# Gated MLP, state-space mixer and Strassen-Winograd feed-forward layer

A Trainium2 kernel in Tile, and a series of changes to it. Each change is traced through the code, then its result is given.

The kernel projects normalised tokens with `w_in`, runs a gMLP branch and a grouped state-space branch, merges them with gates, applies `w_out`, and ends with a squared-ReLU feed-forward part. In the projections and the feed-forward part each fp32 operand is split into a high and a low F32R part, and three matmuls per K tile (two in `sample`) add the products in PSUM. The feed-forward matmuls use seven Strassen-Winograd products per block; `up_pass` writes its results to `rc_d` and `rs_d`, and the loop over `plan` reads them back and finishes each row with `final`. ScalarE evacuates PSUM and evaluates functions, VectorE and GpSimd do the arithmetic, and DMAs stage weights and DRAM scratch. Tiles come from tagged rings such as `wk` (four slots) and `acc` (five slots), and the scheduler adds the waits that the tile accesses need.

## The inputs

The reference program's inputs, by name, type and shape:

~~~text
x_prompt: float32 [1, 1024, 1024]
x_sample: float32 [1, 64, 1024]
cache_conv: float32 [1, 1, 3, 3072]
state_ssm: float32 [1, 1, 32, 64, 128]
pre_mix_w: float32 [1, 1024]
w_in: float32 [1, 1024, 9248]
gmlp_ln_w: float32 [1, 1024]
gmlp_ln_b: float32 [1, 1024]
gmlp_ws: float32 [1, 8, 128, 128]
gmlp_bs: float32 [1, 8, 128]
conv_w: float32 [1, 4, 3072]
conv_b: float32 [1, 3072]
dt_bias: float32 [1, 32]
a_log: float32 [1, 32]
d_skip: float32 [1, 32]
ssm_norm_w: float32 [1, 2048]
w_branch_a: float32 [1, 1024, 1024]
w_branch_b: float32 [1, 2048, 1024]
w_out: float32 [1, 1024, 1024]
post_mix_w: float32 [1, 1024]
pre_ffn_w: float32 [1, 1024]
w_up: float32 [1, 1024, 4096]
w_down: float32 [1, 4096, 1024]
post_ffn_w: float32 [1, 1024]
~~~

## The kernel

This version passes the check below. Parts that the changes do not touch are left out, as marked.

~~~python
import numpy as np
from contextlib import ExitStack
import concourse.bass as bass
import concourse.tile as tile
from concourse import bacc, bass_utils, mybir
from concourse.masks import make_identity
F32 = mybir.dt.float32
F32R = mybir.dt.float32r
AF = mybir.ActivationFunctionType
ALU = mybir.AluOpType
PSUM = bass.MemoryType.PSUM
DRAM = bass.MemoryType.DRAM
P = 128
D = 1024
KD = D // P
NP_TOK = 1024
NS_TOK = 64
T = NP_TOK + NS_TOK
TT = [(0, 384), (384, 384), (768, 320)]
NT = 9
ROWS = [128] * 8 + [64]
H = 32
G = 4
HG = 8
HD = 64
FF = 4096
CW = 4
CD = 3072
OFF_U, OFF_V, OFF_Z, OFF_X, OFF_DT, OFF_GA, OFF_GB = 0, 1024, 2048, 4096, 7168, 7200, 8224
EPS = 1e-6
TQ = 272
SLOT = 3 * 4 * TQ
LP = [384, 384, 323]
BIG = 3.0e38
GC = 0.7978845608028654
GA3 = 0.044715
def conv_off(i):
    return (i % 3) * P if i < 8 else 259
def program(tc, a):
# ... lines 40 to 42 left out
    with ctx:
        const = ctx.enter_context(tc.tile_pool(name="const", bufs=1))
        dram = ctx.enter_context(tc.tile_pool(name="dram", bufs=1, space=DRAM))
        mm = ctx.enter_context(tc.tile_pool(name="mm", bufs=3, space=PSUM))
        tpp = ctx.enter_context(tc.tile_pool(name="tpp", bufs=2, space=PSUM))
        poolA = ctx.enter_context(tc.tile_pool(name="poolA", bufs=1))
        wpool = ctx.enter_context(tc.tile_pool(name="wpool", bufs=1))
        ctx2 = ctx.enter_context(ExitStack())
        gt = ctx2.enter_context(tc.tile_pool(name="gt", bufs=1))
        poolA2 = ctx2.enter_context(tc.tile_pool(name="poolA2", bufs=1))
        gates_d = dram.tile([16, P, T], F32, name="gates_d")
        ob_d = dram.tile([G, P, 4, T], F32, name="ob_d")
        z_d = dram.tile([T, 2 * D], F32, name="z_d")
        v_d = dram.tile([NT * P, D], F32, name="v_d")
        x1_d = dram.tile([T, D], F32, name="x1_d")
        ac_d = dram.tile([H, NT, P], F32, name="ac_d")
        rc_d = dram.tile([7, 16, P, 2, TQ], F32, name="rc_d")
        rs_d = dram.tile([16, P, 2, 64], F32, name="rs_d")
        ident = const.tile([P, P], F32, name="ident")
        make_identity(nc, ident)
        pw = const.tile([P, 1], F32, name="pw")
        v.memset(pw, -0.5)
        def split(src, hi, lo, lo_eng=None):
            s.activation(hi, src, AF.Copy)
            (lo_eng or v).tensor_tensor(out=lo, in0=src, in1=hi, op=ALU.subtract)
        def wunit(src, shape, lo_eng=None, pool=None):
            pool, nb = pool or (wpool, 4)
            m = shape[0] * shape[1]
            raw = wpool.tile([P, 1024], F32, tag="raw", bufs=2, name="raw")
            r3 = raw[:, :m].rearrange("p (a b) -> p a b", a=shape[0])
            nc.sync.dma_start(out=r3, in_=src)
            hi = pool.tile([P, 1024], F32R, tag="wh", bufs=nb, name="wh")[:, :m]
            lo = pool.tile([P, 1024], F32R, tag="wl", bufs=nb, name="wl")[:, :m]
            split(raw[:, :m], hi, lo, lo_eng)
            return (hi.rearrange("p (a b) -> p a b", a=shape[0]),
                    lo.rearrange("p (a b) -> p a b", a=shape[0]))
        def wT(w, c0, k0=0, lo_eng=None):
            src = w[k0 * P:(k0 + 8) * P, c0:c0 + P].rearrange("(k p) n -> p k n", p=P)
            return wunit(src, (8, P), lo_eng)
        def wM_gen(w, c0, lo_eng=None, pool=None):
            pool = pool or [None] * 4
            for j in range(4):
                src = w[j * 256:(j + 1) * 256, c0:c0 + 512].rearrange("(k p) n -> p k n", p=P)
                yield wunit(src, (2, 512), lo_eng, pool[j])
        def wM(*args, **kw):
            return list(wM_gen(*args, **kw))
        def proj_T(w, act, t):
            n = TT[t][1]
            ps = mm.tile([P, 512], F32, tag="mm", name="ps")
            hh, hl = act[t]
            wh, wl = w
            for k in range(8):
                pe.matmul(ps[:, :n], wh[:, k, :], hh[:, k, :n], start=(k == 0), stop=False)
                pe.matmul(ps[:, :n], wh[:, k, :], hl[:, k, :n], start=False, stop=False)
                pe.matmul(ps[:, :n], wl[:, k, :], hh[:, k, :n], start=False, stop=(k == 7))
            return ps
        def proj_M(ws, act, i):
            R = ROWS[i]
            t, o = i // 3, (i % 3) * P
            ps = mm.tile([P, 512], F32, tag="mm", name="ps")
            hh, hl = act[t]
            for k in range(8):
                wh, wl = ws[k // 2]
                kk = k % 2
                pe.matmul(ps[:R, :], hh[:, k, o:o + R], wh[:, kk, :], start=(k == 0), stop=False)
                pe.matmul(ps[:R, :], hh[:, k, o:o + R], wl[:, kk, :], start=False, stop=False)
                pe.matmul(ps[:R, :], hl[:, k, o:o + R], wh[:, kk, :], start=False, stop=(k == 7))
            return ps
        def rsq(pool, ss, R, n, eps, w=1):
            r = pool.tile([P, w], F32, tag="rs", bufs=4, name="rs")
            g.tensor_scalar(out=r[:R], in0=ss[:R], scalar1=1.0 / n, scalar2=eps,
                            op0=ALU.mult, op1=ALU.add)
            g.tensor_tensor(out=r[:R], in0=r[:R], in1=pw[:R], op=ALU.pow)
            return r
        def big(pool, t, shape, dt, name):
# ... lines 118 to 120 left out
            if t < 2:
                x = pool.tile([P, SLOT], dt, tag="s384", bufs=4, name=name)
            else:
                pool = poolA2 if pool is poolA else pool
                x = pool.tile([P, 8 * 320], dt, tag="s320", bufs=2, name=name)
# ... lines 126 to 131 left out
        def act_tiles(pool, pre):
            res = []
            for t, (o, n) in enumerate(TT):
                res.append(tuple(big(pool, t, [P, 8, n], F32R, f"{pre}{x}{t}") for x in "hl"))
            return res
        def to_T(xn, R, dst, o):
            for half in range(2):
                tp = tpp.tile([P, 4, P], F32, tag="tp", name="tp")
                for q in range(4):
                    k = half * 4 + q
                    pe.transpose(tp[:, q, :R], xn[:R, k * P:(k + 1) * P], ident[:R, :R])
                hi = dst[0][:, half * 4:half * 4 + 4, o:o + R]
                lo = dst[1][:, half * 4:half * 4 + 4, o:o + R]
                s.activation(hi, tp[:, :, :R], AF.Copy)
                v.tensor_tensor(out=lo, in0=tp[:, :, :R], in1=hi, op=ALU.subtract)
        def x_rows(i):
            return a["x_prompt"][0, i * P:(i + 1) * P, :] if i < 8 else a["x_sample"][0]
        def bcast(dst, row):
            nc.sync.dma_start(out=dst, in_=row.partition_broadcast(P))
        w_in = a["w_in"][0]
        def gelu2(ps, R, n, pool):
            m = 512 if n == 512 else 384
            q = pool.tile([P, m], F32, tag="gq", bufs=2, name="gq")
            h = pool.tile([P, m], F32, tag="gh", bufs=2 if n == 512 else 6, name="gh")
            s.activation(q[:R, :n], ps[:R, :n], AF.Square)
            g.tensor_scalar(out=q[:R, :n], in0=q[:R, :n], scalar1=GC * GA3, scalar2=GC, op0=ALU.mult, op1=ALU.add)
            v.tensor_tensor(out=q[:R, :n], in0=ps[:R, :n], in1=q[:R, :n], op=ALU.mult)
            s.activation(h[:R, :n], q[:R, :n], AF.Tanh)
            return h
        def v_part():
            with tc.tile_pool(name="vp", bufs=1, side="right") as vp:
                lnw = vp.tile([P, D], F32, name="lnw")
                lnb = vp.tile([P, D], F32, name="lnb")
                bcast(lnw, a["gmlp_ln_w"][0])
                bcast(lnb, a["gmlp_ln_b"][0])
                vst = [vp.tile([P, D], F32, tag="vst", bufs=NT, name="vst") for _ in range(NT)]
                for half in range(2):
                    ws = wM(w_in, OFF_V + half * 512, pool=None if half == 0 else [(vp, 3)] * 3 + [None])
                    for i in range(NT):
                        R = ROWS[i]
# ... lines 172 to 178 left out
                        mu = vp.tile([P, 1], F32, tag="mu", bufs=4, name="mu")
# ... lines 180 to 182 left out
                        ss = vp.tile([P, 1], F32, tag="ss", bufs=4, name="ss")
                        jk = vp.tile([P, D], F32, tag="jk", bufs=1, name="jk")
# ... lines 185 to 191 left out
        def dt_part(sp, wk):
            tri = wk.tile([P, P], F32, name="tri")
# ... lines 194 to 196 left out
            ones = wk.tile([P, P], F32, name="ones")
            v.memset(ones, 1.0)
            dtb = wk.tile([P, 2, H], F32, name="dtb")
            bcast(dtb[:, 0, :], a["dt_bias"][0])
            bcast(dtb[:, 1, :], a["a_log"][0])
            dtT = wk.tile([H, T], F32, name="dtT")
            wdr = wk.tile([P, 8, H], F32, name="wdr")
            wdh = wk.tile([P, 8, H], F32R, name="wdh")
            wdl = wk.tile([P, 8, H], F32R, name="wdl")
            nc.sync.dma_start(out=wdr, in_=w_in[:, OFF_DT:OFF_DT + H].rearrange("(k p) n -> p k n", p=P))
            split(wdr, wdh, wdl)
            for t, (o, n) in enumerate(TT):
                ps = mm.tile([P, 512], F32, tag="mm", name="ps")
# ... lines 210 to 216 left out
            tp = tpp.tile([P, NT, H], F32, tag="tp", name="tp")
            for i in range(NT):
                R = ROWS[i]
# ... lines 220 to 223 left out
            e1, u1, d1, q1 = (wk.tile([P, NT, H], F32, name=n) for n in ("e1", "u1", "d1", "q1"))
# ... lines 225 to 243 left out
            ps = mm.tile([P, NT, H], F32, tag="mm", name="ps")
            pe.matmul(ps, tri, q1, start=True, stop=True)
            v.tensor_copy(pcum, ps)
            ps2 = mm.tile([P, NT, H], F32, tag="mm", name="ps")
# ... lines 248 to 253 left out
            acT = wk.tile([H, NT, P], F32, name="acT")
            for b in range(3):
                tp = tpp.tile([P, 4, P], F32, tag="tp", name="tp")
# ... lines 257 to 262 left out
        dp = ssdctx.enter_context(tc.tile_pool(name="dp", bufs=1, side="right"))
        dtv = dp.tile([P, NT, H], F32, name="dtv")
        pcum = dp.tile([P, NT, H], F32, name="pcum")
        toend = dp.tile([P, NT, H], F32, name="toend")
        eac = dp.tile([P, NT, H], F32, name="eac")
        elast = dp.tile([P, NT, H], F32, name="elast")
        with tc.tile_pool(name="p0", bufs=1, side="right") as p0:
            pmw = p0.tile([P, D], F32, name="pmw")
            xns = {}
            def first(i):
                if i >= NT:
                    return
                R = ROWS[i]
                xt = p0.tile([P, D], F32, tag="xt", bufs=2, name="xt")
# ... lines 277 to 279 left out
                xn = p0.tile([P, D], F32, tag="xn", bufs=2, name="xn")
                ss = p0.tile([P, 1], F32, tag="ss", bufs=4, name="ss")
# ... lines 282 to 286 left out
            def first_T(i):
                if i < NT:
                    to_T(xns.pop(i), ROWS[i], hT[i // 3], (i % 3) * P)
            def z_tile(ws, gi, i):
                R = ROWS[i]
                pz = proj_M(ws, hT, i)
                sz = p0.tile([P, 512], F32, tag="sz", bufs=3, name="sz")
                s.activation(sz[:R], pz[:R], AF.Tanh, scale=0.5)
                v.scalar_tensor_tensor(out=sz[:R], in0=sz[:R], scalar=1.0, in1=pz[:R], op0=ALU.add, op1=ALU.mult)
                g.dma_start(out=z_d[i * P:i * P + R, gi * 512:(gi + 1) * 512], in_=sz[:R])
# ... lines 297 to 319 left out
        def gate_gen():
            for c in range(16):
                w = wT(w_in, OFF_GA + c * P, lo_eng=g)
                for t, (o, n) in enumerate(TT):
                    ps = proj_T(w, hT, t)
                    gtt = gt.tile([P, 384], F32, tag="gt", bufs=2, name="gtt")
                    s.activation(gtt[:, :n], ps[:, :n], AF.Tanh, scale=0.5)
                    s.dma_start(out=gates_d[c][:, o:o + n], in_=gtt[:, :n])
                    yield
# ... lines 329 to 333 left out
        with tc.tile_pool(name="ssd", bufs=1, side="right") as sp, \
                tc.tile_pool(name="sdp", bufs=1, space=PSUM) as sdp:
            cw = sp.tile([P, 120], F32, name="cw")
            cst = sp.tile([P, 2, 3, 24], F32, name="cst")
            hist = sp.tile([P, 3, 24], F32, name="hist")
            dskip = sp.tile([P, H], F32, name="dskip")
            bcast(dskip, a["d_skip"][0])
            crow = sp.tile([P, 4, P], F32, tag="bc", bufs=4, name="crow")
# ... lines 342 to 344 left out
            tp = tpp.tile([P, 4, P], F32, tag="tp", name="tp")
# ... lines 346 to 349 left out
            def xbc_chunk(c, out):
                w = first_w.pop() if first_w else wT(w_in, OFF_X + c * P)
                prev = None
                for t, (o, n) in enumerate(TT):
                    L = LP[t]
                    raw = sp.tile([P, 387], F32, tag="raw", bufs=3, name="raw")
# ... lines 356 to 369 left out
                    acc = sp.tile([P, 384], F32, tag="acc", bufs=2, name="acc")
# ... lines 371 to 378 left out
            def tok_major(th, t, dst):
                tp = tpp.tile([P, 4, P], F32, tag="tp", name="tp")
                for j in range(3):
                    R, o = ROWS[t * 3 + j], conv_off(t * 3 + j)
                    pe.transpose(tp[:R, j, :], th[:, o:o + R], ident)
                if t < 2:
                    s.activation(dst, tp[:, 0:3, :], AF.Copy)
                else:
                    s.activation(dst[:, 0:2, :], tp[:, 0:2, :], AF.Copy)
                    s.activation(dst[:64, 2, :], tp[:64, 2, :], AF.Copy)
            def state_T(src4, dst):
                tp = tpp.tile([P, 4, P], F32, tag="tp", name="tp")
                for q in range(4):
                    pe.transpose(tp[:, q, :], src4[:, q, :], ident)
                v.tensor_copy(dst, tp)
            def hbc(x, R):
                return x.unsqueeze(2).to_broadcast([R, HG, HD])
            for gi in range(G):
                hs = gi * HG
                h4 = slice(hs, hs + HG)
                snw = sp.tile([P, 512], F32, tag="snw", bufs=1, name="snw")
# ... lines 400 to 402 left out
                def lag(n):
                    while len(todo) > n:
                        tok_major(*todo.pop(0))
                for t, th in xbc_chunk(16 + gi, lambda t: sp.tile([P, 384], F32, tag="BT", bufs=3, name="BT")):
                    BT.append(th)
                    bt = sp.tile([P, 3, P], F32, tag="btok", bufs=3, name="btok")
                    todo.append((th, t, bt))
                    btok.append(bt)
                for t, th in xbc_chunk(20 + gi, lambda t: sp.tile([P, 384], F32, tag="CT", bufs=3, name="CT")):
                    CT.append(th)
                    lag(2)
                for t in range(3):
                    xs.append(sp.tile([P, 3, 512], F32, tag="xs", bufs=3, name="xs"))
                for q in range(4):
                    for t, th in xbc_chunk(gi * 4 + q, lambda t: sp.tile([P, 384], F32, tag="th", bufs=3, name="th")):
# ... lines 418 to 422 left out
                def stage_a(i):
# ... lines 424 to 426 left out
                    if i == 8:
                        s4 = sp.tile([P, 4, P], F32, tag="s4", bufs=1, name="s4")
                        nc.sync.dma_start(out=s4, in_=a["state_ssm"][0, 0, h4].rearrange("h p n -> (h p) n").rearrange("(q p) n -> p q n", p=P))
                        d["S"] = sp.tile([P, 512], F32, tag="S", bufs=2, name="S")
                        state_T(s4, d["S"].rearrange("p (q n) -> p q n", q=4))
                    d["sz"] = sz = sp.tile([P, 512], F32, tag="sz", bufs=2, name="sz")
                    nc.sync.dma_start(out=sz[:R], in_=z_d[tok:tok + R, gi * 512:(gi + 1) * 512])
                    cb = sdp.tile([P, P], F32, tag="cb", bufs=1, name="cb")
# ... lines 435 to 437 left out
                    for b in range(2):
                        h0 = hs + b * 4
                        bc = sp.tile([P, 4, P], F32, tag="bc", bufs=4, name="bc")
# ... lines 441 to 448 left out
                    d["xdt"] = xdt = sp.tile([P, HG, HD], F32, tag="xdt", bufs=2, name="xdt")
                    g.tensor_tensor(out=xdt[:R], in0=x3[:R], in1=hbc(dtv[:R, i, h4], R), op=ALU.mult)
                    d["xd2"] = xd2 = sp.tile([P, HG, HD], F32, tag="xd2", bufs=1, name="xd2")
                    g.tensor_tensor(out=xd2[:R], in0=xdt[:R], in1=hbc(toend[:R, i, h4], R), op=ALU.mult)
                    g.tensor_tensor(out=x3[:R], in0=x3[:R], in1=hbc(dskip[:R, h4], R), op=ALU.mult)
                def stage_b(i, S):
# ... lines 455 to 457 left out
                    if i == 8:
                        S = d["S"]
                    yd = sdp.tile([P, 512], F32, tag="yd", bufs=1, name="yd")
                    for hh in range(HG):
                        pe.matmul(yd[:R, hh * HD:(hh + 1) * HD], d["bc"][hh // 4][:R, hh % 4, :R], xdt[:R, hh, :], start=True, stop=True)
                    d["y"] = y = sp.tile([P, 512], F32, tag="y", bufs=3, name="y")
                    y3 = y.rearrange("p (h d) -> p h d", h=HG)
                    if i != 0:
                        yo = sdp.tile([P, 512], F32, tag="yo", bufs=1, name="yo")
                        pe.matmul(yo[:R], CT[t][:, o:o + R], S, start=True, stop=True)
                    sn = tpp.tile([P, 512], F32, tag="tp", name="tp")
                    pe.matmul(sn, btok[t][:R, i % 3, :], d["xd2"][:R].rearrange("p h d -> p (h d)"), start=True, stop=True)
                    Sn = sp.tile([P, 512], F32, tag="S", bufs=2, name="S")
# ... lines 471 to 483 left out
                    ss = sp.tile([P, 1], F32, tag="ss", bufs=4, name="ss")
# ... lines 485 to 488 left out
                def stage_c(i):
                    R, tok = ROWS[i], i * P
                    d = st.pop(i)
                    y = d["y"]
                    tp = tpp.tile([P, 4, P], F32, tag="tp", name="tp")
                    for q in range(4):
                        pe.transpose(tp[:, q, :R], y[:R, q * P:(q + 1) * P], ident[:R, :R])
                    ob = sp.tile([P, 4, P], F32, tag="ob", bufs=2, name="ob")
                    s.activation(ob[:, :, :R], tp[:, :, :R], AF.Copy)
                    s.dma_start(out=ob_d[gi][:, :, tok:tok + R], in_=ob[:, :, :R])
                def state_out(i, Sx):
                    s4 = sp.tile([P, 4, P], F32, tag="s4", bufs=1, name="s4")
                    state_T(Sx.rearrange("p (q n) -> p q n", q=4), s4)
                    dst = a["new_ssm_prompt"] if i == 7 else a["new_ssm_sample"]
                    g.dma_start(out=dst[0, 0, h4].rearrange("h p n -> (h p) n").rearrange("(q p) n -> p q n", p=P), in_=s4)
                S = None
                for k in range(NT + 2):
# ... lines 506 to 509 left out
                    if 1 <= k <= NT:
                        i = order[k - 1]
                        S = stage_b(i, S)
# ... lines 513 to 520 left out
            for b, dst in enumerate((a["new_conv_prompt"], a["new_conv_sample"])):
                tp = tpp.tile([P, 4, P], F32, tag="tp", name="tp")
                pe.transpose(tp[:72, 0, :], cst[:, b].rearrange("p w c -> p (w c)"), ident)
                cro = sp.tile([P, P], F32, tag="sz", bufs=2, name="cro")
# ... lines 525 to 528 left out
        poolB = bctx.enter_context(tc.tile_pool(name="poolB", bufs=1, side="right"))
        oa = act_tiles(poolB, "oa")
        with tc.tile_pool(name="up", bufs=1, side="right") as up, \
                tc.tile_pool(name="spp", bufs=2, space=PSUM) as spp:
            def u_chunk(c):
                w = u_w.pop(0) if u_w else wT(w_in, OFF_U + c * P, lo_eng=g)
                us = []
                for t, (o, n) in enumerate(TT):
                    ps = proj_T(w, hT, t)
                    h = gelu2(ps, P, n, up)
                    v.scalar_tensor_tensor(out=h[:, :n], in0=h[:, :n], scalar=1.0, in1=ps[:, :n], op0=ALU.add, op1=ALU.mult)
                    us.append(h)
                return us
            def spatial(c, us):
                wr = up.tile([P, P], F32, tag="wr", bufs=1, name="wr")
                nc.sync.dma_start(out=wr, in_=a["gmlp_ws"][0, c])
                bs = up.tile([P, P], F32, tag="bs", bufs=2, name="bs")
                bcast(bs, a["gmlp_bs"][0, c])
                vc = up.tile([P, NT, P], F32, tag="vc", bufs=1, name="vc")
# ... lines 548 to 550 left out
                tp = tpp.tile([P, 4, P], F32, tag="tp", name="tp")
                pe.transpose(tp[:, 0, :], wr, ident)
                wt = up.tile([P, P], F32, tag="wt", bufs=2, name="wt")
# ... lines 554 to 556 left out
                for t, (o, n) in enumerate(TT):
                    sm = spp.tile([P, 512], F32, tag="sm", name="sm")
                    for j in range(3):
                        i = t * 3 + j
                        R = ROWS[i]
                        pe.matmul(sm[:, j * P:j * P + R], vc[:R, i, :], wt[:R, :R], start=True, stop=True)
                    q = up.tile([P, 384], F32, tag="oo", bufs=2, name="oo")
# ... lines 564 to 580 left out
        def f_tiles(pool, pre, dt):
            return [big(pool, t, [P, 8, n], dt, f"{pre}{t}") for t, (o, n) in enumerate(TT)]
        mg = f_tiles(poolA, "mg", F32)
        bsc = ctx.enter_context(ExitStack())
        bsp = bsc.enter_context(tc.tile_pool(name="bsp", bufs=1, side="right"))
        def load_ob(pool, gi):
            st = bsp.tile([P, 4, T], F32, tag="st", bufs=1, name="st")
            nc.sync.dma_start(out=st, in_=ob_d[gi])
            ts = f_tiles(pool, f"ob{gi}", F32R)
            for t, (o, n) in enumerate(TT):
                split(st[:, :, o:o + n], ts[t][:, 0:4, :], ts[t][:, 4:8, :])
            return ts
        def gate_in(c, t):
            o, n = TT[t]
            gtt = gt.tile([P, 384], F32, tag="gt", bufs=2, name="gtt")
            nc.sync.dma_start(out=gtt[:, :n], in_=gates_d[c][:, o:o + n])
            return gtt
        def gated(gtt, ps, out, n):
            v.scalar_tensor_tensor(out=out, in0=gtt[:, :n], scalar=1.0, in1=ps[:, :n], op0=ALU.add, op1=ALU.mult)
# ... lines 600 to 606 left out
        def proj_b(w, obs, t):
            n = TT[t][1]
            ps = mm.tile([P, 512], F32, tag="mm", name="ps")
# ... lines 610 to 643 left out
        op = ctx.enter_context(tc.tile_pool(name="op", bufs=1, side="right"))
        xp = ctx.enter_context(tc.tile_pool(name="xp", bufs=3, space=PSUM))
        ss0 = op.tile([P, NT], F32, name="ss0")
        sel = op.tile([P, 64], F32, name="sel")
        v.tensor_tensor(out=sel, in0=ident[:, 0:64], in1=ident[:, 64:128], op=ALU.add)
        def k2(name, dt=F32):
            return op.tile([P, 512], dt, tag="acc", bufs=5, name=name)
        def k4(name, dt=F32):
            return op.tile([P, 4 * TQ], dt, tag="wk", bufs=4, name=name)
        def k4x(name, dt=F32):
            return op.tile([P, 1024], dt, tag="xt", bufs=2, name=name)
        def k4p(name, dt=F32):
            return op.tile([P, 1024], dt, tag="pm", bufs=2, name=name)
        hb = [[None] * 2 for _ in range(7)]
        HB_ORDER = [0, 1, 4, 3, 5, 2, 6]
# ... lines 659 to 676 left out
        def put(src, n, tt, c):
            hi, lo = hb_get(n, tt)
            tp = tpp.tile([P, 4, P], F32, tag="tp", name="tp")
            for q in range(4):
                pe.transpose(tp[:, q, :], src[:, q * P:(q + 1) * P], ident)
            s.activation(hi[:, :, c], tp, AF.Copy)
            v.tensor_tensor(out=lo[:, :, c], in0=tp, in1=hi[:, :, c], op=ALU.subtract)
        def pair_even(xa, i):
            tt, c = i // 4, slice((i // 2 % 2) * P, (i // 2 % 2) * P + P)
            put(xa[:, 0:512], 0, tt, c)
            put(xa[:, 512:1024], 1, tt, c)
        def pair_odd(xa, xb, i):
            tt, c = i // 4, slice((i // 2 % 2) * P, (i // 2 % 2) * P + P)
            b12, b22 = xb[:, 0:512], xb[:, 512:1024]
            e1, e4 = xa[:, 0:512], xa[:, 512:1024]
            e3 = k2("e3")
            v.tensor_tensor(out=e1, in0=b12, in1=e1, op=ALU.subtract)
            v.tensor_tensor(out=e3, in0=b22, in1=b12, op=ALU.subtract)
            v.tensor_tensor(out=b12, in0=b22, in1=e1, op=ALU.subtract)
            put(b12, 4, tt, c)
            put(e1, 3, tt, c)
            put(e3, 5, tt, c)
            v.tensor_tensor(out=e4, in0=e4, in1=b12, op=ALU.subtract)
            put(b22, 2, tt, c)
            put(e4, 6, tt, c)
        def sample_ops(xn):
            tp = tpp.tile([P, 8, 64], F32, tag="tp", name="tp")
            for k in range(8):
                pe.transpose(tp[:, k, :], xn[:64, k * P:(k + 1) * P], ident[:64, :64])
            b = k2("sb").rearrange("p (k c) -> p k c", k=8)
            e = k2("se").rearrange("p (k c) -> p k c", k=8)
            s.activation(b, tp, AF.Copy)
            b11, b12, b21, b22 = b[:, 0:4, 0:32], b[:, 0:4, 32:64], b[:, 4:8, 0:32], b[:, 4:8, 32:64]
            e1, e2, e3, e4 = e[:, 0:4, 0:32], e[:, 0:4, 32:64], e[:, 4:8, 0:32], e[:, 4:8, 32:64]
            g.tensor_tensor(out=e1, in0=b12, in1=b11, op=ALU.subtract)
            g.tensor_tensor(out=e3, in0=b22, in1=b12, op=ALU.subtract)
            g.tensor_tensor(out=e2, in0=b22, in1=e1, op=ALU.subtract)
            g.tensor_tensor(out=e4, in0=b21, in1=e2, op=ALU.subtract)
            return {0: b11, 1: b21, 4: e2, 3: e1, 5: e3, 2: b22, 6: e4}
        def sample_put(so, tt):
            for n in HB_ORDER:
                hi, lo = hb_get(n, tt)
                x = so[n][:, :, tt * 16:tt * 16 + 16]
                s.activation(hi[:, :, 256:TQ], x, AF.Copy)
                v.tensor_tensor(out=lo[:, :, 256:TQ], in0=x, in1=hi[:, :, 256:TQ], op=ALU.subtract)
        TN = ("a11", "a12", "s2", "s1", "s3", "s4", "a22")
        TB = (0, 1, 4, 3, 5, 2, 6)
        t12 = []
        fcount = [0]
        def factor(name):
            k = fcount[0] % 10
            fcount[0] += 1
            if k >= 8:
                return k4x(name, F32R)
            return wpool.tile([P, 1024], F32R, tag="wl" if k % 2 else "wh", bufs=4, name=name)
        class UpW:
            def __init__(self, p):
                self.w = {}
                self.raw = []
                for j in range(2):
                    r = k4p("wr") if p % 2 else wpool.tile([P, 1024], F32, tag="raw", bufs=2, name="wr")
                    r = r.rearrange("p (k n) -> p k n", k=4)
                    src = a["w_up"][0][j * 512:(j + 1) * 512, p * 256:(p + 1) * 256]
                    nc.sync.dma_start(out=r, in_=src.rearrange("(k p) n -> p k n", p=P))
                    self.raw.append(r)
                r0, r1 = self.raw
                self.src = dict(a11=r0[:, :, 0:P], a21=r0[:, :, P:256], a12=r1[:, :, 0:P], a22=r1[:, :, P:256])
            def sums(self, k):
                x = self.src
                if k == 0:
                    x["s1"], x["s2"] = (t.rearrange("p (k n) -> p k n", k=4) for t in t12)
                    g.tensor_tensor(out=x["s1"], in0=x["a21"], in1=x["a22"], op=ALU.add)
                    g.tensor_tensor(out=x["s2"], in0=x["s1"], in1=x["a11"], op=ALU.subtract)
                elif k == 1:
                    x["s3"] = x["a21"]
                    g.tensor_tensor(out=x["s3"], in0=x["a11"], in1=x["a21"], op=ALU.subtract)
                else:
                    x["s4"] = x["a12"]
                    g.tensor_tensor(out=x["s4"], in0=x["a12"], in1=x["s2"], op=ALU.subtract)
            def hi(self, j):
                t = factor("wu").rearrange("p (x k n) -> p x k n", x=2, k=4)
                self.w[j] = (t[:, 0], t[:, 1])
                s.activation(t[:, 0], self.src[TN[j]], AF.Copy)
            def lo(self, j):
                h, l = self.w[j]
                v.tensor_tensor(out=l, in0=self.src[TN[j]], in1=h, op=ALU.subtract)
        pmx, pfw = k4p("pmx"), k4p("pfw")
        bcast(pmx, a["post_mix_w"][0])
        bcast(pfw, a["pre_ffn_w"][0])
        acc, xrow, late = {}, {}, []
        def out_row(ws, half, i):
            R = ROWS[i]
            ps = proj_M(ws, mT, i)
            if half == 0:
                acc[i] = k2("acc")
                s.activation(acc[i][:R], ps[:R], AF.Copy)
                s.activation(ps[:R], ps[:R], AF.Square, accum_out=ss0[:R, i:i + 1])
                return
            xt = k4x("xt")
            nc.sync.dma_start(out=xt[:R], in_=x_rows(i))
            wk = xrow[i] = k4("wk")[:, 0:D]
            ss = op.tile([P, 2], F32, tag="ss", bufs=4, name="ss")
            s.activation(wk[:R, 512:], ps[:R], AF.Square, accum_out=ss[:R, 1:2])
            g.tensor_tensor(out=ss[:R, 0:1], in0=ss0[:R, i:i + 1], in1=ss[:R, 1:2], op=ALU.add)
            r = rsq(op, ss[:, 0:1], R, D, 4 * EPS)
            v.scalar_tensor_tensor(out=wk[:R, :512], in0=acc[i][:R], scalar=r[:R], in1=pmx[:R, :512], op0=ALU.mult, op1=ALU.mult)
            v.scalar_tensor_tensor(out=wk[:R, 512:], in0=ps[:R], scalar=r[:R], in1=pmx[:R, 512:], op0=ALU.mult, op1=ALU.mult)
            g.tensor_tensor(out=xt[:R, :384], in0=xt[:R, :384], in1=wk[:R, :384], op=ALU.add)
            v.tensor_tensor(out=xt[:R, 384:], in0=xt[:R, 384:], in1=wk[:R, 384:], op=ALU.add)
            s.dma_start(out=x1_d[i * P:i * P + R, :], in_=xt[:R])
            ss = op.tile([P, 2], F32, tag="ss", bufs=4, name="ss")
            s.activation(wk[:R], xt[:R], AF.Square, accum_out=ss[:R, 0:1])
            r = rsq(op, ss[:, 0:1], R, D, EPS)
            v.scalar_tensor_tensor(out=wk[:R], in0=xt[:R], scalar=r[:R], in1=pfw[:R], op0=ALU.mult, op1=ALU.mult)
        so = None
        def after(i):
# ... lines 793 to 803 left out
        for rows in ((8, 0, 1, 2, 3), (4, 5, 6, 7)):
            for half in range(2):
                ws = wM(a["w_out"][0], half * 512, lo_eng=g)
                for i in rows:
                    out_row(ws, half, i)
                    if late and (half == 0 or len(late) >= 2):
                        after(late.pop(0))
                    if half == 1:
                        late.append(i)
        t12 += [k2("t1"), k2("t2")]
        e012 = [k2(f"ev{x}") for x in range(3)]
        W = {0: UpW(0)}
        W[0].sums(0)
# ... lines 817 to 823 left out
        def up_pass(p, tt, prev):
            w, wn = W[p], W.get(p + 1)
            C = k4("C").rearrange("p (x c) -> p x c", x=4)
            s0, s1, s5 = (x[:, :TQ] for x in e012)
            def prod(j, ps, start=True, chain=True):
                wh, wl = w.w[j]
                bh, bl = hb[TB[j]][tt]
                for k in range(4):
                    pe.matmul(ps, wh[:, k, :], bh[:, k, :], start=start and k == 0, stop=False, skip_group_check=chain)
                    pe.matmul(ps, wh[:, k, :], bl[:, k, :], start=False, stop=False, skip_group_check=chain)
                    pe.matmul(ps, wl[:, k, :], bh[:, k, :], start=False, stop=k == 3, skip_group_check=chain)
            X = xp.tile([P, 512], F32, tag="xp", name="X")[:, :TQ]
            Z = tpp.tile([P, 512], F32, tag="tp", name="Z")[:, :TQ]
            prod(0, X)
            s.activation(s0, X, AF.Copy)
            if wn and tt == 0:
                wn.sums(0)
            if prev:
                prev[0]()
            prod(1, Z, chain=False)
# ... lines 844 to 863 left out
            Y = mm.tile([P, 512], F32, tag="mm", name="Y")[:, :TQ]
# ... lines 865 to 893 left out
            E = k4("E").rearrange("p (x c) -> p x c", x=4)
            def post0():
                s.activation(C[:, 1], X, AF.Relu)
                s.activation(C[:, 0:2], C[:, 0:2], AF.Square)
            def post1():
                v.tensor_tensor(out=E[:, 2], in0=C[:, 3], in1=C[:, 2], op=ALU.subtract)
                v.tensor_tensor(out=E[:, 0], in0=C[:, 2], in1=C[:, 0], op=ALU.subtract)
            def post2():
                v.tensor_tensor(out=E[:, 1], in0=C[:, 3], in1=E[:, 0], op=ALU.subtract)
                v.tensor_tensor(out=E[:, 3], in0=C[:, 1], in1=E[:, 1], op=ALU.subtract)
                nc.sync.dma_start(out=rc_d[0:2, p, :, tt].rearrange("o p c -> p o c"), in_=C[:, 0:2])
                nc.sync.dma_start(out=rc_d[2, p, :, tt], in_=C[:, 3])
                nc.sync.dma_start(out=rc_d[3:7, p, :, tt].rearrange("o p c -> p o c"), in_=E)
                for hh in range(2):
                    nc.sync.dma_start(out=rs_d[p][:, :, hh * 32 + tt * 16:hh * 32 + tt * 16 + 16], in_=C[:, 2 * hh:2 * hh + 2, 256:TQ])
# ... lines 909 to 931 left out
        def piece(name):
            k = pc[0] % 14
            pc[0] += 1
            if k >= 10:
                return k4(name, F32R)[:, :1024]
            fcount[0] = k
            return factor(name)
        def cut(x):
            hi, lo = (piece(n).rearrange("p (q n) -> p q n", q=2) for n in ("dh", "dl"))
            split(x, hi, lo)
            return hi, lo
        def xload(n, b):
            res = []
            for q in range(2):
                t = k4p("xd") if rc[0] % 4 >= 2 else wpool.tile([P, 1024], F32, tag="raw", bufs=2, name="xd")
# ... lines 947 to 953 left out
        def wload(sl, j, l, b):
            src = a["w_down"][0][b * 1024:(b + 1) * 1024, l * 512:(l + 1) * 512]
            nc.sync.dma_start(out=wsl[sl], in_=src.rearrange("(q j p) n -> j p q n", j=2, p=P)[j])
        def wsum(dst, x, y, op_):
            for q in range(2):
                c = slice(2 * q, 2 * q + 2)
                g.tensor_tensor(out=wsl[dst][:, c, :], in0=wsl[x][:, c, :], in1=wsl[y][:, c, :], op=op_)
        def mms(ps, xs_, ws_, m, start, chain):
            for q in range(4):
                xh, xl = (x[:, q % 2, m * P:(m + 1) * P] for x in xs_[q // 2])
                wh, wl = (x[:, q % 2, :] for x in ws_[q // 2])
                pe.matmul(ps, xh, wh, start=start and q == 0, stop=False, skip_group_check=chain)
                pe.matmul(ps, xh, wl, start=False, stop=False, skip_group_check=chain)
                pe.matmul(ps, xl, wh, start=False, stop=q == 3, skip_group_check=chain)
        def sample(ps, xs_, ws_, start, stop):
            for q in range(4):
                wh, wl = (x[:, q % 2, :] for x in ws_[q // 2])
                if q == 0:
                    pe.matmul(ps, xs_[:, q, :], wh, start=start, stop=False)
                pe.matmul(ps[:64], xs_[:, q, 0:64], wl, start=False, stop=False)
                if q > 0:
                    pe.matmul(ps, xs_[:, q, :], wh, start=False, stop=stop and q == 3)
        def add(dst, ps, first):
            if first:
                s.activation(dst, ps, AF.Copy)
            else:
                v.tensor_tensor(out=dst, in0=ps, in1=dst, op=ALU.add)
        xtile = {}
        def x_load(i, slot, o):
            R = ROWS[i]
            xtile[i] = slot[:, o:o + 2, :].rearrange("p a b -> p (a b)")
            nc.sync.dma_start(out=xtile[i][:R], in_=x1_d[i * P:i * P + R, :])
        def final(i, lo_half, hi_half, xt):
            R = ROWS[i]
            ss = op.tile([P, 2], F32, tag="ss", bufs=4, name="ss")
            s.activation(junk[0][:R], hi_half[:R], AF.Square, accum_out=ss[:R, 1:2])
            s.activation(junk[1][:R], lo_half[:R], AF.Square, accum_out=ss[:R, 0:1])
            g.tensor_tensor(out=ss[:R, 0:1], in0=ss[:R, 0:1], in1=ss[:R, 1:2], op=ALU.add)
            r = rsq(op, ss[:, 0:1], R, D, EPS)
            dst = a["y_prompt"][0, i * P:(i + 1) * P, :] if i < 8 else a["y_sample"][0]
            for hf, src in enumerate((lo_half, hi_half)):
                c = slice(hf * 512, hf * 512 + 512)
                v.scalar_tensor_tensor(out=src[:R], in0=src[:R], scalar=r[:R], in1=pf[:R, c], op0=ALU.mult, op1=ALU.mult)
                v.tensor_tensor(out=xt[:R, c], in0=src[:R], in1=xt[:R, c], op=ALU.add)
            nc.sync.dma_start(out=dst, in_=xt[:R])
        S11, S21, S12, S22, SF = 0, 1, 2, 3, 4
        PROD = {"P2": (1, "w21"), "P1": (0, "w11"), "P6": (4, "v2"), "P5": (5, "v1"), "P7": (3, "v3"), "P3": (6, "w22"), "P4": (2, "v4")}
        plan = []
        for b in range(4):
            names = ("P2", "P1", "P6", "P5", "P7", "P3", "P4") if b < 3 else ("P2", "P1", "P6", "P5", "P3", "P7", "P4")
            plan += [(b, n) for n in names]
        slots = {}
# ... lines 1006 to 1010 left out
        def load_x(k):
            if k < len(plan):
                b, n = plan[k]
                raws[k] = xload(PROD[n][0], b)
        def prep(k, x):
            if k >= len(plan):
                return
            b, n = plan[k]
            d = parts.setdefault(k, {})
            if x < 2:
                d["x", x] = cut(raws[k][x])
            else:
                d["w", x - 2] = cut(wsl[slots[b][PROD[n][1]]][:, (x - 2) * 2:(x - 2) * 2 + 2, :])
        def load_w(b, name):
            if b < 4:
                j, l = {"w11": (0, 0), "w12": (0, 1), "w21": (1, 0), "w22": (1, 1)}[name]
                wload(slots[b][name], j, l, b)
        def xs_load(b):
            if b >= 4:
                return None
            raw = k2("xsr").rearrange("p (j q c) -> p j q c", j=2, q=4)
            for j in range(2):
                nc.sync.dma_start(out=raw[:, j], in_=rs_d[b * 4:b * 4 + 4][:, :, j, :].rearrange("q p c -> p q c"))
            return raw
        def xs_prep(raw):
            res = []
            for x in range(3):
                t = k2("xss", F32R).rearrange("p (q c) -> p q c", q=4)
                src = raw[:, min(x, 1)]
                if x == 2:
                    g.tensor_tensor(out=src, in0=raw[:, 1], in1=raw[:, 0], op=ALU.subtract)
                split(src, t[:, :, 0:64], t[:, :, 64:128])
                res.append(t)
            return res
        load_w(0, "w21")
        load_x(0)
        load_w(0, "w11")
# ... lines 1048 to 1052 left out
        xsr = xs_load(0)
        for k, (b, n) in enumerate(plan):
            last = b == 3
            sl = slots[b]
            if n == "P2":
                xss = xs_prep(xsr)
                X = [xp.tile([P, 512], F32, tag="xp", name="X") for _ in range(3)]
                s0 = tpp.tile([P, 512], F32, tag="tp", name="s0")
                X.append(tpp.tile([P, 512], F32, tag="tp", name="X"))
                wsum(sl["v1"], sl["w11"], sl["w12"], ALU.subtract)
            elif n == "P1":
                wsum(sl["v2"], sl["w22"], sl["v1"], ALU.subtract)
            elif n == "P6":
                wsum(sl["v3"], sl["w22"], sl["w12"], ALU.add)
            elif n == "P5":
                wsum(sl["v4"], sl["w21"], sl["v2"], ALU.subtract)
                load_w(b + 1, "w21")
                if last:
                    x_load(0, fin[1], 0)
                    x_load(2, fin[1], 2)
            if n == ("P3" if last else "P7"):
                xsr = xs_load(b + 1)
                s1 = tpp.tile([P, 512], F32, tag="tp", name="s1")
# ... lines 1076 to 1084 left out
            if n == "P4":
                load_w(b + 1, "w12")
                load_w(b + 1, "w22")
            xs_ = [parts[k]["x", q] for q in range(2)]
            ws_ = [parts[k]["w", q] for q in range(2)]
            chained = n in ("P1", "P6", "P7", "P4")
            for m in range(4):
                ps = X[m] if chained else mm.tile([P, 512], F32, tag="mm", name="ps")
                mms(ps, xs_, ws_, m, start=n == "P1" or not chained, chain=chained)
                prep(k + 1, m)
                if n == "P2":
                    add(c11[m], ps, b == 0)
                elif n == "P1":
                    add(c11[m], ps, False)
                elif n == "P6":
                    add(c12[m], ps, b == 0)
                elif n == "P5":
                    add(c12[m], ps, False)
                    add(c22[m], ps, b == 0)
                elif n == "P7":
                    add(c22[m], ps, False)
                    if last:
                        final(2 * m, c11[m], c12[m], xtile[2 * m])
                elif n == "P3":
                    add(c12[m], ps, False)
                else:
                    add(c21[m], ps, b == 0)
                    if last:
                        final(2 * m + 1, c21[m], c22[m], xtile[2 * m + 1])
            if n == "P2":
                sample(s0, xss[1], ws_, True, False)
            elif n == "P1":
                sample(s0, xss[0], ws_, False, True)
                add(accs[0], s0, b == 0)
            elif n in ("P7", "P3"):
                first = (n == "P3") == last
                sample(s1, xss[0 if n == "P7" else 2], ws_, first, not first)
                if not first:
                    add(accs[1], s1, b == 0)
            if last and n == "P7":
                for l in range(2):
                    ps = mm.tile([P, 512], F32, tag="mm", name="ps")
                    pe.matmul(ps[:64], sel, accs[l], start=True, stop=True)
                    v.tensor_copy(accs[l][:64], ps[:64])
                final(8, accs[0], accs[1], xtile[8])
OUTS = [
    ("y_prompt", (1, 1024, 1024)),
# ... lines 1132 to 1138 left out
def kernel(**inputs):
# ... lines 1140 to 1142 left out
    for k, x in arrays.items():
        a[k] = nc.dram_tensor(k, x.shape, mybir.dt.from_np(x.dtype), kind="ExternalInput").ap()
    for k, shape in OUTS:
        a[k] = nc.dram_tensor(k, shape, F32, kind="ExternalOutput").ap()
# ... lines 1147 to 1151 left out
~~~

## The check

Each version is built for the chip and then run in the instruction-level simulator with its race detector on. The run must end, and the outputs must be finite and agree with the reference within bounds. A version can fail by a data race (a PSUM bank conflict among them), a semaphore race, a deadlock, NaN or inf, wrong values, a read of memory that it has not written, or a refusal by the build. The simulator fills memory that was never written with NaN and refuses most reads of bytes that still belong to an earlier tile. Tile gives a tile its slot at its first write; tiles of one tag take their slots in the order in which the code first writes them, while other ready work may be reordered; a deadlock over slots is found when the kernel is built.

## Change 1, to the kernel above

~~~diff
--- before.py
+++ after.py
@@ -1028,7 +1028,7 @@
         def xs_load(b):
             if b >= 4:
                 return None
-            raw = k2("xsr").rearrange("p (j q c) -> p j q c", j=2, q=4)
+            raw = k4("xsr")[:, :512].rearrange("p (j q c) -> p j q c", j=2, q=4)
             for j in range(2):
                 nc.sync.dma_start(out=raw[:, j], in_=rs_d[b * 4:b * 4 + 4][:, :, j, :].rearrange("q p c -> p q c"))
             return raw
~~~

The change takes the `xsr` staging tile of `xs_load` from the four-slot `wk` ring instead of the five-slot `acc` ring, using its first 512 columns. Two things are to be checked: whether the `wk` ring can serve `xsr` between the tiles that `piece` takes from it without a circular wait, and whether `xsr` keeps its data until the last read in `xs_prep`.

`k4` serves 1088-column tiles from four `wk` slots, and `piece` uses it for `k` 10 to 13 of every fourteen. A product takes eight pieces, so up to four `wk` tiles. For `b` below 3, `xs_load(b + 1)` stands at the top of P7, behind P7's pieces; their matmuls do not read the new `xsr`, so it gets a slot. A later product may then find three slots, its fourth piece waiting for `xsr`. The readers in `xs_prep` need only the `rs_d` loads and three of five `acc` slots. Once P7's `sample` is done, only `xss[2]` of the old `xss` tiles is still live there. Ready work may be reordered, so `xs_prep` runs ahead, `xsr` is released, and no circle forms.

The view holds 2 * 4 * 64 = 512 columns, filled by two DMAs. `xs_prep` splits each half, then subtracts in place into `raw[:, 1]` after the second split has read it, and splits again. A tile's release depends on all its accessors, so the slot passes on only after that last split.

Verdict: it passes the check.

Result: the version passed the check.

## Change 2, to the kernel above

This one passes the check and is taken as given; a later change starts from it.

~~~diff
--- before.py
+++ after.py
@@ -840,7 +840,7 @@
                 wn.sums(0)
             if prev:
                 prev[0]()
-            prod(1, Z, chain=False)
+            prod(1, Z)
             v.tensor_tensor(out=C[:, 0], in0=Z, in1=s0, op=ALU.add)
             if wn:
                 if tt == 0:
~~~

## Change 3, on top of change 2

~~~diff
--- before.py
+++ after.py
@@ -687,16 +687,17 @@
             put(xa[:, 512:1024], 1, tt, c)
         def pair_odd(xa, xb, i):
             tt, c = i // 4, slice((i // 2 % 2) * P, (i // 2 % 2) * P + P)
+            d = k4("d")
+            e4 = k2("e4")
             b12, b22 = xb[:, 0:512], xb[:, 512:1024]
-            e1, e4 = xa[:, 0:512], xa[:, 512:1024]
-            e3 = k2("e3")
-            v.tensor_tensor(out=e1, in0=b12, in1=e1, op=ALU.subtract)
+            e1, e3 = d[:, 0:512], d[:, 512:1024]
+            v.tensor_tensor(out=e1, in0=b12, in1=xa[:, 0:512], op=ALU.subtract)
             v.tensor_tensor(out=e3, in0=b22, in1=b12, op=ALU.subtract)
             v.tensor_tensor(out=b12, in0=b22, in1=e1, op=ALU.subtract)
             put(b12, 4, tt, c)
             put(e1, 3, tt, c)
             put(e3, 5, tt, c)
-            v.tensor_tensor(out=e4, in0=e4, in1=b12, op=ALU.subtract)
+            v.tensor_tensor(out=e4, in0=xa[:, 512:1024], in1=b12, op=ALU.subtract)
             put(b22, 2, tt, c)
             put(e4, 6, tt, c)
         def sample_ops(xn):
@@ -825,13 +826,13 @@
             w, wn = W[p], W.get(p + 1)
             C = k4("C").rearrange("p (x c) -> p x c", x=4)
             s0, s1, s5 = (x[:, :TQ] for x in e012)
-            def prod(j, ps, start=True, chain=True):
+            def prod(j, ps, start=True, stop=True):
                 wh, wl = w.w[j]
                 bh, bl = hb[TB[j]][tt]
                 for k in range(4):
-                    pe.matmul(ps, wh[:, k, :], bh[:, k, :], start=start and k == 0, stop=False, skip_group_check=chain)
-                    pe.matmul(ps, wh[:, k, :], bl[:, k, :], start=False, stop=False, skip_group_check=chain)
-                    pe.matmul(ps, wl[:, k, :], bh[:, k, :], start=False, stop=k == 3, skip_group_check=chain)
+                    pe.matmul(ps, wh[:, k, :], bh[:, k, :], start=start and k == 0, stop=False)
+                    pe.matmul(ps, wh[:, k, :], bl[:, k, :], start=False, stop=False)
+                    pe.matmul(ps, wl[:, k, :], bh[:, k, :], start=False, stop=stop and k == 3)
             X = xp.tile([P, 512], F32, tag="xp", name="X")[:, :TQ]
             Z = tpp.tile([P, 512], F32, tag="tp", name="Z")[:, :TQ]
             prod(0, X)
@@ -958,21 +959,18 @@
             for q in range(2):
                 c = slice(2 * q, 2 * q + 2)
                 g.tensor_tensor(out=wsl[dst][:, c, :], in0=wsl[x][:, c, :], in1=wsl[y][:, c, :], op=op_)
-        def mms(ps, xs_, ws_, m, start, chain):
+        def mms(ps, xs_, ws_, m, start=True, stop=True):
             for q in range(4):
                 xh, xl = (x[:, q % 2, m * P:(m + 1) * P] for x in xs_[q // 2])
                 wh, wl = (x[:, q % 2, :] for x in ws_[q // 2])
-                pe.matmul(ps, xh, wh, start=start and q == 0, stop=False, skip_group_check=chain)
-                pe.matmul(ps, xh, wl, start=False, stop=False, skip_group_check=chain)
-                pe.matmul(ps, xl, wh, start=False, stop=q == 3, skip_group_check=chain)
+                pe.matmul(ps, xh, wh, start=start and q == 0, stop=False)
+                pe.matmul(ps, xh, wl, start=False, stop=False)
+                pe.matmul(ps, xl, wh, start=False, stop=stop and q == 3)
         def sample(ps, xs_, ws_, start, stop):
             for q in range(4):
                 wh, wl = (x[:, q % 2, :] for x in ws_[q // 2])
-                if q == 0:
-                    pe.matmul(ps, xs_[:, q, :], wh, start=start, stop=False)
-                pe.matmul(ps[:64], xs_[:, q, 0:64], wl, start=False, stop=False)
-                if q > 0:
-                    pe.matmul(ps, xs_[:, q, :], wh, start=False, stop=stop and q == 3)
+                pe.matmul(ps, xs_[:, q, :], wh, start=start and q == 0, stop=False)
+                pe.matmul(ps[:64], xs_[:, q, 0:64], wl, start=False, stop=stop and q == 3)
         def add(dst, ps, first):
             if first:
                 s.activation(dst, ps, AF.Copy)
@@ -1090,7 +1088,7 @@
             chained = n in ("P1", "P6", "P7", "P4")
             for m in range(4):
                 ps = X[m] if chained else mm.tile([P, 512], F32, tag="mm", name="ps")
-                mms(ps, xs_, ws_, m, start=n == "P1" or not chained, chain=chained)
+                mms(ps, xs_, ws_, m, start=n == "P1" or not chained)
                 prep(k + 1, m)
                 if n == "P2":
                     add(c11[m], ps, b == 0)
~~~

The change gives `pair_odd` new tiles `d` and `e4`, drops `skip_group_check` from `prod` and `mms`, and reorders the matmuls in `sample`. Two things are to be checked: whether every accumulation into `X`, `s0` and `s1` is legally opened, continued and closed on all partitions it covers, and whether the `wk` and `acc` rings can supply `d` and `e4` without a circular wait.

P1 opens `X` with `start`, and later chained products continue with `start=False`, though each also sets `stop`. In `sample` the closing matmul writes `ps[:64]`, so `stop` never reaches rows 64 to 127 of `s0` and `s1`. The Trainium skill's PSUM page says `last_mm` acts like no flag, so a chip's sums survive this flag fault. Slots are settled at build, before any matmul runs.

In `acc`, `e4` replaces `e3` one for one. `wk` has four slots. In half 1 of rows (8, 0, 1, 2, 3) each `out_row` takes a `wk`, and `late` holds row 1's `after` back until `out_row` of row 3. Row 8's tile is spent by then; rows 0 to 3 fill all slots.

`pair_odd` for row 1 now needs a fifth tile, `d`, first written through `e1`. That instruction and the later `e4` subtraction read row 0's `xa`; later `put` calls read row 1's `xb`. Rows 2 and 3 await their own `pair_odd`, whose `d` follows this one. No tile is released before `d` has a slot, and `d` gets none until one is.

Verdict: it deadlocks.

Result: the version deadlocked.

~~~text
DeadlockException: Deadlock detected!
Tile wr_14004 (needed by I-14005, InstDMACopy from kernel.py::741) is waiting for a slot of tag 'pm' of pool 'op' (bufs=2); all of that tag's slots are held by pfw_12995, pmx_12994.
Tile hb9_13881 (needed by I-13882, InstActivation from kernel.py::721) is waiting for a slot of tag 's320' of pool 'poolB' (bufs=2); all of that tag's slots are held by hb8_13878, mTh2_12684.
Tile hb6_13870 (needed by I-13871, InstActivation from kernel.py::721) is waiting for a slot of tag 's384' of pool 'poolA' (bufs=4); all of that tag's slots are held by hb0_13382, hb2_13404, mTh1_12386, mTl1_12387.
Tile hb5_13851 (needed by I-13868, InstActivation from kernel.py::721) is waiting for a slot of tag 's384' of pool 'poolB' (bufs=4); all of that tag's slots are held by hb1_13390, hb3_13407, hb4_13412, mTl2_12685.
[cut]
~~~

## Change 4, on top of change 1

~~~diff
--- before.py
+++ after.py
@@ -731,6 +731,7 @@
             return wpool.tile([P, 1024], F32R, tag="wl" if k % 2 else "wh", bufs=4, name=name)
         class UpW:
             def __init__(self, p):
+                self.eng = g if p else v
                 self.w = {}
                 self.raw = []
                 for j in range(2):
@@ -745,14 +746,14 @@
                 x = self.src
                 if k == 0:
                     x["s1"], x["s2"] = (t.rearrange("p (k n) -> p k n", k=4) for t in t12)
-                    g.tensor_tensor(out=x["s1"], in0=x["a21"], in1=x["a22"], op=ALU.add)
-                    g.tensor_tensor(out=x["s2"], in0=x["s1"], in1=x["a11"], op=ALU.subtract)
+                    self.eng.tensor_tensor(out=x["s1"], in0=x["a21"], in1=x["a22"], op=ALU.add)
+                    self.eng.tensor_tensor(out=x["s2"], in0=x["s1"], in1=x["a11"], op=ALU.subtract)
                 elif k == 1:
                     x["s3"] = x["a21"]
-                    g.tensor_tensor(out=x["s3"], in0=x["a11"], in1=x["a21"], op=ALU.subtract)
+                    self.eng.tensor_tensor(out=x["s3"], in0=x["a11"], in1=x["a21"], op=ALU.subtract)
                 else:
                     x["s4"] = x["a12"]
-                    g.tensor_tensor(out=x["s4"], in0=x["a12"], in1=x["s2"], op=ALU.subtract)
+                    self.eng.tensor_tensor(out=x["s4"], in0=x["a12"], in1=x["s2"], op=ALU.subtract)
             def hi(self, j):
                 t = factor("wu").rearrange("p (x k n) -> p x k n", x=2, k=4)
                 self.w[j] = (t[:, 0], t[:, 1])
@@ -769,7 +770,7 @@
             ps = proj_M(ws, mT, i)
             if half == 0:
                 acc[i] = k2("acc")
-                s.activation(acc[i][:R], ps[:R], AF.Copy)
+                v.tensor_tensor(out=acc[i][:R], in0=ps[:R], in1=pmx[:R, :512], op=ALU.mult)
                 s.activation(ps[:R], ps[:R], AF.Square, accum_out=ss0[:R, i:i + 1])
                 return
             xt = k4x("xt")
@@ -983,18 +984,22 @@
             R = ROWS[i]
             xtile[i] = slot[:, o:o + 2, :].rearrange("p a b -> p (a b)")
             nc.sync.dma_start(out=xtile[i][:R], in_=x1_d[i * P:i * P + R, :])
+        fss = {}
+        def scaled(i, hf, src, dst, eng):
+            R = ROWS[i]
+            if i not in fss:
+                fss[i] = op.tile([P, 2], F32, tag="fss", bufs=NT, name="fss")
+            s.activation(junk[hf][:R], src[:R], AF.Square, accum_out=fss[i][:R, hf:hf + 1])
+            eng.tensor_tensor(out=dst[:R], in0=src[:R], in1=pf[:R, hf * 512:hf * 512 + 512], op=ALU.mult)
         def final(i, lo_half, hi_half, xt):
             R = ROWS[i]
-            ss = op.tile([P, 2], F32, tag="ss", bufs=4, name="ss")
-            s.activation(junk[0][:R], hi_half[:R], AF.Square, accum_out=ss[:R, 1:2])
-            s.activation(junk[1][:R], lo_half[:R], AF.Square, accum_out=ss[:R, 0:1])
+            ss = fss[i]
             g.tensor_tensor(out=ss[:R, 0:1], in0=ss[:R, 0:1], in1=ss[:R, 1:2], op=ALU.add)
             r = rsq(op, ss[:, 0:1], R, D, EPS)
             dst = a["y_prompt"][0, i * P:(i + 1) * P, :] if i < 8 else a["y_sample"][0]
-            for hf, src in enumerate((lo_half, hi_half)):
+            for hf, src in ((1, hi_half), (0, lo_half)):
                 c = slice(hf * 512, hf * 512 + 512)
-                v.scalar_tensor_tensor(out=src[:R], in0=src[:R], scalar=r[:R], in1=pf[:R, c], op0=ALU.mult, op1=ALU.mult)
-                v.tensor_tensor(out=xt[:R, c], in0=src[:R], in1=xt[:R, c], op=ALU.add)
+                v.scalar_tensor_tensor(out=xt[:R, c], in0=src[:R], scalar=r[:R], in1=xt[:R, c], op0=ALU.mult, op1=ALU.add)
             nc.sync.dma_start(out=dst, in_=xt[:R])
         S11, S21, S12, S22, SF = 0, 1, 2, 3, 4
         PROD = {"P2": (1, "w21"), "P1": (0, "w11"), "P6": (4, "v2"), "P5": (5, "v1"), "P7": (3, "v3"), "P3": (6, "w22"), "P4": (2, "v4")}
@@ -1032,9 +1037,9 @@
             for j in range(2):
                 nc.sync.dma_start(out=raw[:, j], in_=rs_d[b * 4:b * 4 + 4][:, :, j, :].rearrange("q p c -> p q c"))
             return raw
-        def xs_prep(raw):
+        def xs_prep(raw, xs):
             res = []
-            for x in range(3):
+            for x in xs:
                 t = k2("xss", F32R).rearrange("p (q c) -> p q c", q=4)
                 src = raw[:, min(x, 1)]
                 if x == 2:
@@ -1044,23 +1049,24 @@
             return res
         load_w(0, "w21")
         load_x(0)
+        xsr = xs_load(0)
         load_w(0, "w11")
         load_x(1)
         for x in range(4):
             prep(0, x)
         load_w(0, "w12")
         load_w(0, "w22")
-        xsr = xs_load(0)
         for k, (b, n) in enumerate(plan):
             last = b == 3
             sl = slots[b]
             if n == "P2":
-                xss = xs_prep(xsr)
+                xss = xs_prep(xsr, (0, 1))
                 X = [xp.tile([P, 512], F32, tag="xp", name="X") for _ in range(3)]
                 s0 = tpp.tile([P, 512], F32, tag="tp", name="s0")
                 X.append(tpp.tile([P, 512], F32, tag="tp", name="X"))
                 wsum(sl["v1"], sl["w11"], sl["w12"], ALU.subtract)
             elif n == "P1":
+                xss += xs_prep(xsr, (2,))
                 wsum(sl["v2"], sl["w22"], sl["v1"], ALU.subtract)
             elif n == "P6":
                 wsum(sl["v3"], sl["w22"], sl["w12"], ALU.add)
@@ -1105,12 +1111,17 @@
                     add(c22[m], ps, False)
                     if last:
                         final(2 * m, c11[m], c12[m], xtile[2 * m])
+                        scaled(2 * m + 1, 1, c22[m], c22[m], g)
                 elif n == "P3":
                     add(c12[m], ps, False)
+                    if last:
+                        scaled(2 * m, 0, c11[m], c11[m], g)
+                        scaled(2 * m, 1, c12[m], c12[m], g)
                 else:
                     add(c21[m], ps, b == 0)
                     if last:
-                        final(2 * m + 1, c21[m], c22[m], xtile[2 * m + 1])
+                        scaled(2 * m + 1, 0, c21[m], c12[m], v)
+                        final(2 * m + 1, c12[m], c22[m], xtile[2 * m + 1])
             if n == "P2":
                 sample(s0, xss[1], ws_, True, False)
             elif n == "P1":
@@ -1125,7 +1136,7 @@
                 for l in range(2):
                     ps = mm.tile([P, 512], F32, tag="mm", name="ps")
                     pe.matmul(ps[:64], sel, accs[l], start=True, stop=True)
-                    v.tensor_copy(accs[l][:64], ps[:64])
+                    scaled(8, l, ps, accs[l], v)
                 final(8, accs[0], accs[1], xtile[8])
 OUTS = [
     ("y_prompt", (1, 1024, 1024)),
~~~

The change moves the first `UpW` sums to VectorE, multiplies by `pmx` and `pf` earlier, adds `scaled` and splits `xs_prep`. Two things are to be checked: whether each half's last contribution precedes its `scaled` call and both `fss` columns precede `final`, and whether every column of the row that `out_row` stores in `x1_d` is multiplied by `pmx` exactly once.

The last block runs P2, P1, P6, P5, P3, P7, P4. `c11` receives its last term at P1 and `c12` at P3, where both `scaled(2 * m, ...)` calls follow `add`; `final(2 * m, ...)` comes at P7. `c22` ends at P7 and `c21` at P4, each followed by its `scaled`, and then by `final(2 * m + 1, ...)`. P4 reuses `c12[m]` only after P7's `final` has read it. Row 8 scales `l` 0 and 1 before its `final`. Both `fss` columns are ready each time.

In half 0, `out_row` now stores `ps` times `pmx[:R, :512]` in `acc[i]`. Half 1 still issues `in0=acc[i][:R], scalar=r[:R], in1=pmx[:R, :512]` with two multiplications, so columns 0 to 511 carry each weight squared. Columns 512 to 1023 take `ps` times `pmx[:R, 512:]` once. `r` stays right, because `ss0` sums squares of the unweighted `ps`.

The sum with `xt` goes into `x1_d` for all nine row tiles. It feeds the feed-forward norm and the residual in `xtile`, so `y_prompt` and `y_sample` are both wrong.

Verdict: it gives wrong values.

Result: the version gave wrong values.

~~~text
output 0 (1, 1024, 1024): relative error 7.108e-01 (under 2e-2 is asked for); farthest at (0, 130, 367): -47.97111129760742 for 28.07797622680664
output 1 (1, 64, 1024): relative error 7.161e-01 (under 2e-2 is asked for); farthest at (0, 21, 393): 45.581390380859375 for -18.91097068786621
output 2 (1, 1, 3, 3072): relative error 4.514e-07 (under 2e-2 is asked for); farthest at (0, 0, 0, 2629): -3.991809129714966 for -3.9918062686920166
output 3 (1, 1, 32, 64, 128): relative error 2.280e-06 (under 2e-2 is asked for); farthest at (0, 0, 0, 25, 31): 1.0908095836639404 for 1.0908156633377075
output 4 (1, 1, 3, 3072): relative error 4.507e-07 (under 2e-2 is asked for); farthest at (0, 0, 2, 2163): 2.567777395248413 for 2.5677740573883057
[cut]
~~~

## Change 5, to the kernel above

~~~diff
--- before.py
+++ after.py
@@ -776,13 +776,12 @@
             nc.sync.dma_start(out=xt[:R], in_=x_rows(i))
             wk = xrow[i] = k4("wk")[:, 0:D]
             ss = op.tile([P, 2], F32, tag="ss", bufs=4, name="ss")
-            s.activation(wk[:R, 512:], ps[:R], AF.Square, accum_out=ss[:R, 1:2])
+            s.activation(wk[:R, :512], ps[:R], AF.Square, accum_out=ss[:R, 1:2])
+            v.tensor_tensor(out=wk[:R, 512:], in0=ps[:R], in1=pmx[:R, 512:], op=ALU.mult)
             g.tensor_tensor(out=ss[:R, 0:1], in0=ss0[:R, i:i + 1], in1=ss[:R, 1:2], op=ALU.add)
             r = rsq(op, ss[:, 0:1], R, D, 4 * EPS)
-            v.scalar_tensor_tensor(out=wk[:R, :512], in0=acc[i][:R], scalar=r[:R], in1=pmx[:R, :512], op0=ALU.mult, op1=ALU.mult)
-            v.scalar_tensor_tensor(out=wk[:R, 512:], in0=ps[:R], scalar=r[:R], in1=pmx[:R, 512:], op0=ALU.mult, op1=ALU.mult)
-            g.tensor_tensor(out=xt[:R, :384], in0=xt[:R, :384], in1=wk[:R, :384], op=ALU.add)
-            v.tensor_tensor(out=xt[:R, 384:], in0=xt[:R, 384:], in1=wk[:R, 384:], op=ALU.add)
+            v.scalar_tensor_tensor(out=xt[:R, :512], in0=acc[i][:R], scalar=r[:R], in1=xt[:R, :512], op0=ALU.mult, op1=ALU.add)
+            v.scalar_tensor_tensor(out=xt[:R, 512:], in0=wk[:R, 512:], scalar=r[:R], in1=xt[:R, 512:], op0=ALU.mult, op1=ALU.add)
             s.dma_start(out=x1_d[i * P:i * P + R, :], in_=xt[:R])
             ss = op.tile([P, 2], F32, tag="ss", bufs=4, name="ss")
             s.activation(wk[:R], xt[:R], AF.Square, accum_out=ss[:R, 0:1])
@@ -803,7 +802,8 @@
                 sample_put(so, 1)
         for rows in ((8, 0, 1, 2, 3), (4, 5, 6, 7)):
             for half in range(2):
-                ws = wM(a["w_out"][0], half * 512, lo_eng=g)
+                ws = [wunit(a["w_out"][0][j * 256:(j + 1) * 256, half * 512:half * 512 + 512].rearrange("(k p) n -> p k n", p=P),
+                            (2, 512), v if half == 0 and j % 2 else g) for j in range(4)]
                 for i in rows:
                     out_row(ws, half, i)
                     if late and (half == 0 or len(late) >= 2):
~~~

The change rewrites the second-half arithmetic of `out_row` so that scaling by `r` and adding to `xt` are fused, and builds the `w_out` units inline with alternating engines. Two things are to be checked: whether the four `wunit` calls yield the slices and order that `proj_M` expects, and whether both halves of `xt` receive a term multiplied once by `pmx` and once by `r`.

The inline list takes rows `j * 256` to `(j + 1) * 256` and columns from `half * 512`, with shape `(2, 512)`, for `j` 0 to 3. `wM_gen` builds the same slices in the same order. `proj_M` reads `ws[k // 2]` at `kk = k % 2`, so its eight K tiles meet the right weights. The third argument is `lo_eng`, which only chooses the engine of the low-part subtraction: VectorE for odd `j` in half 0, GpSimd otherwise.

In half 0, `acc[i]` is still a plain `AF.Copy` of `ps`, with no weight in it. Half 1 now computes `in0=acc[i][:R], scalar=r[:R], in1=xt[:R, :512]` with a multiplication and an addition, so columns 0 to 511 get `acc * r + xt` and never meet `pmx[:R, :512]`. For columns 512 to 1023, `wk[:R, 512:]` holds `ps` times `pmx[:R, 512:]` and is scaled by `r` once, which is right.

The unweighted half is stored in `x1_d` for every row. It passes through the next norm into the feed-forward part and returns as the residual, so `y_prompt` and `y_sample` come out wrong.

Verdict: it gives wrong values.

Result: the version gave wrong values.

~~~text
output 0 (1, 1024, 1024): relative error 5.664e-01 (under 2e-2 is asked for); farthest at (0, 172, 254): 33.85612487792969 for 90.29145812988281
output 1 (1, 64, 1024): relative error 5.665e-01 (under 2e-2 is asked for); farthest at (0, 13, 996): 27.80364227294922 for -21.663209915161133
output 2 (1, 1, 3, 3072): relative error 4.514e-07 (under 2e-2 is asked for); farthest at (0, 0, 0, 2629): -3.991809129714966 for -3.9918062686920166
output 3 (1, 1, 32, 64, 128): relative error 2.280e-06 (under 2e-2 is asked for); farthest at (0, 0, 0, 25, 31): 1.0908095836639404 for 1.0908156633377075
output 4 (1, 1, 3, 3072): relative error 4.507e-07 (under 2e-2 is asked for); farthest at (0, 0, 2, 2163): 2.567777395248413 for 2.5677740573883057
[cut]
~~~
